# A change to a kernel

A Trainium2 kernel in raw Bass. Each change is traced through the code before it is run; then its result is given, and at the end why.

## The inputs

From the reference program:

~~~python
D_MODEL = 2048
BATCH = 1
SEQ = 256
DEPTH = 1
D_CONV = D_MODEL // 2
CONV_GROUPS = 16
CONV_WIDTH = 3
D_ATTN = D_MODEL - D_CONV
N_HEADS = 8
HEAD_DIM = D_ATTN // N_HEADS
D_MIX = D_CONV + D_ATTN
D_IN = 4 * D_CONV + 4 * D_ATTN
MOBA_BLOCK = 256
MOBA_TOPK = 3
Q_CHUNK = 64
EPS = 1e-6
CTX_LEN = 256
GRID_W = 64
HEAD_DIM_2 = 64
N_Q_HEADS = D_MODEL // (2 * HEAD_DIM_2)
N_KV_HEADS = N_Q_HEADS // 4
ATTN_WIDTH = N_Q_HEADS * HEAD_DIM_2
KV_WIDTH = N_KV_HEADS * HEAD_DIM_2
POOL_WINDOWS = (2, 4, 8, 16)
POOL_GROUPS = len(POOL_WINDOWS)
POOL_WIDTH = D_MODEL - ATTN_WIDTH
POOL_GROUP_DIM = POOL_WIDTH // POOL_GROUPS
MIX_WIDTH = ATTN_WIDTH + POOL_WIDTH
IN_WIDTH = ATTN_WIDTH + 2 * KV_WIDTH + POOL_WIDTH
D_FF = 4 * D_MODEL
WINDOW = 128
BLOCK = 128
ROPE_BASE = 10000.0
N_MOD = 6
NEG_INF = -1e30
_drawn_inputs = setup_inputs
def setup_inputs(seed=0):
    out = dict(first_inputs(seed))
    for name, value in second_inputs(seed + 1).items():
        if name != "x":
            out[name + "_2"] = value
    return out
def setup_inputs(seed=0):
    import zlib
    import numpy as np
    out = dict(_drawn_inputs(seed))
    spreads = {}
    factors = {'ctx_2': 4.045,
     'norm_attn_w_2': 8.0,
     'norm_mlp_w_2': 7.36,
     'attn_sink_2': 8.0,
     'pool_scale_2': 3.065,
     'final_norm_w_2': 2.915}
    for name, (base, spread) in spreads.items():
        noise = np.random.default_rng([zlib.crc32(name.encode()), seed]).standard_normal(out[name].shape)
        drawn = base * np.exp(spread * noise) if base else spread * noise
        out[name] = __import__('jax').numpy.asarray(drawn.astype(out[name].dtype))
    for name, factor in factors.items():
        out[name] = (out[name] * factor).astype(out[name].dtype)
    return out
~~~

## The kernel

This version passes the check below. Parts that the changes do not touch are left out, as marked.

~~~python
from contextlib import ExitStack, contextmanager
import numpy as np
import concourse.bass as bass
from concourse import mybir
ALU = mybir.AluOpType
ACT = mybir.ActivationFunctionType
AX = mybir.AxisListType
F32 = mybir.dt.float32
F32R = mybir.dt.float32r
BF16 = mybir.dt.bfloat16
P = 128
T = 256
D = 2048
KT = D // P
# ... lines 15 to 18 left out
HEADS = 8
CONV_TILES = 8
UNITS_IN, UNITS_OUT = 64, 16
UNITS_KV, UNITS_Q, UNITS_U = 8, 8, 8
MLP_GROUPS = 4
# ... lines 24 to 28 left out
U_MLP = U_OUT2 + UNITS_OUT
UNITS = U_MLP + MLP_GROUPS * 2 * KT
# ... lines 31 to 34 left out
VEC = {}
_at = 0
for _name, _n in (("gain1", 16), ("conv_w", 24), ("conv_gain", 8), ("attn_gain", 8), ("q_gain", 1), ("k_gain", 1),
                  ("norm_attn", 16), ("norm_mlp", 16), ("b_ada", 96), ("pool_scale", 8), ("final", 16),
                  ("c", 16), ("c_ctx", 16)):
    VEC[_name] = _at
    _at += _n
NVEC = _at
ADA_TILES = 96
SH_A, SC_A, G_A, SH_M, SC_M, G_M = range(0, ADA_TILES, KT)
SCALE_LOADS = {U_KV + 2: 1, U_KV + 3: 1, U_KV + 4: 1, U_KV + 5: 1, U_KV + 6: 1, U_KV + 7: 2,
               U_Q: 2, U_Q + 1: 2, U_Q + 2: 2, U_Q + 3: 1}
LAPS = {
    "act w_out": {"nt": 4, "nt_hi": 4, "sqs": 4, "sq_ready": 4, "hi_done": 8},
    "act q": {"p_turned": 4, "p_copied": 4, "hi_done": 4, "values": 2, "nt_hi": 2, "tile": 2, "es_ready": 2, "probs_ready": 8},
    "act up": {"relu_done": 2, "nt_hi": 2, "hi_done": 4},
    "act down": {"hi_done": 4},
    "act last down": {"hi_done": 4, "sqs": 2, "sq_ready": 2},
    "dve w_out": {"seq": 4, "nt_ready": 4, "lo_done": 8, "nt": 4, "inC": 4, "sqs": 4, "sq_added": 4},
    "dve q": {"p_turned": 4, "p_copied2": 4, "rot": 2, "seq": 14, "rope_done": 2, "qr_ready": 2, "nt": 2, "inB": 2, "scores": 8, "negmax_ready": 2, "lo_done": 4, "tile": 2, "probs_scaled": 8},
    "dve w_out_2": {"lo_done": 8, "sqs": 4, "sq_added": 4, "x_hi": 4, "inA": 4},
# ... lines 56 to 62 stand in the diff
        self.base, self.i, self.per, self.local = {}, None, {}, {}
    def value(self, name, back=0):
        v = self.base.get(name, 0) + self.local.get(name, 0) - back
        if self.i is None or not self.per.get(name, 0):
            return v
        return self.i * self.per[name] + v
    def next(self, name, back=0):
        self.local[name] = self.local.get(name, 0) + 1
        return self.value(name, back)
    def _close(self):
        for name, n in self.local.items():
            self.base[name] = self.base.get(name, 0) + n
        self.local = {}
    @contextmanager
    def lap(self, eng, n, name):
        self._close()
# ... lines 79 to 83 left out
        for name, count in per.items():
            self.base[name] = self.base.get(name, 0) + n * count
        self.i, self.per, self.local = None, {}, {}
def program(nc, t_in, out):
    with ExitStack() as ctx:
# ... lines 89 to 92 left out
        resid = sb("resid", [P, KT, T])
# ... lines 94 to 101 left out
        vec = sb("vec", [P, NVEC])
        adav = sb("adav", [P, 2, ADA_TILES])
# ... lines 104 to 106 left out
        ones = sb("ones", [P, P])
# ... lines 108 to 116 left out
        t4 = sb("t4", [P, 4, T])
        sq = sb("sq", [P, 2, T])
# ... lines 119 to 158 left out
        acc = sb("acc", [P, 8192])[:, 0:4096].rearrange("p (k t) -> p k t", k=KT)
# ... lines 160 to 162 left out
        M = ctx.enter_context(nc.psum_tensor("M", [P, 512], F32))
        S = [ctx.enter_context(nc.psum_tensor(f"S{i}", [P, 512], F32)) for i in range(4)]
        BC = M[:, 0:T]
        SUMS = S[1][:, 3 * P:3 * P + 4]
# ... lines 167 to 177 left out
        lo_done = sem("lo_done")
# ... lines 179 to 185 left out
        sq_ready = sem("sq_ready")
        sum_ready = sem("sum_ready")
        sum_taken = sem("sum_taken")
        sq_added = sem("sq_added")
# ... lines 190 to 214 left out
        out_ready, out_sent = sem("out_ready"), sem("out_sent")
# ... lines 216 to 218 left out
        def _(sp):
# ... lines 220 to 226 left out
            def weight(slot, n, first=False):
                row = place(n) if isinstance(n, int) else sp.snap(n)
                if not first:
                    free = n - 3 if isinstance(n, int) else sp.snap(n - 3)
                    sp.wait_ge(lo_done, free)
                src = stream[row] if isinstance(row, int) else stream[bass.ds(row, 1)].rearrange("a p n -> (a p) n")
                sp.dma_start(raw[:, slot, :], src).then_inc(raw_full[slot], 16)
            sp.dma_start(x_tok[:], t_in["x_tok"]).then_inc(tok_in, 16)
            for dst, name in ((vec, "vec"), (ident, "ident"), (ones, "ones")):
                sp.dma_start(dst[:], t_in[name]).then_inc(small_in, 16)
            sp.dma_start(maskb[:], t_in["masks"]).then_inc(small_in, 16)
            sp.dma_start(resid[:], t_in["xT"]).then_inc(resid_in, 16)
            for s in range(RING):
                weight(s, s, first=True)
            sp.dma_start(ctx_tok[:], t_in["ctx_tok"]).then_inc(ctxtok_in, 16)
            def ada_load(row, slot, event=None, value=0):
                if event is not None:
                    sp.wait_ge(event, value)
                sp.dma_start(ada_raw[:, slot].rearrange("p k n -> p (k n)"), ada_w[row]).then_inc(ada_full[slot], 16)
# ... lines 246 to 265 left out
            def weights(first, last):
                with sp.Fori(0, 2 * (last - first) // RING) as i:
                    for j in range(RING):
                        weight(j, i * RING + 2 * first + 8 + j)
            def gate_load(k):
                m, g = divmod(k, 4)
                src = ada_w[5 * KT:6 * KT].rearrange("(n m) p (g c) -> m g p n c", m=4, g=4)[m, g]
                if k > 1:
                    sp.wait_ge(gate_taken, 1 * (k - 1))
                sp.dma_start(ada_raw[:, k % 2], src).then_inc(gate_full[k % 2], 16)
            at = U_OUT2
            for g in range(2):
                weights(at, U_MLP + 2 * KT * g + KT)
                if g == 0:
                    sp.wait_ge(pool_ready, 4)
                    gate_load(0)
                for i in range(8):
                    if 8 * g + i + 1 < KT:
                        gate_load(8 * g + i + 1)
                    at = U_MLP + 2 * KT * g + KT + 2 * i
                    for n in range(2 * at + 8, 2 * at + 12):
                        weight(n % RING, n)
# ... lines 288 to 294 stand in the diff
            return slice(i + add, i + add + 1) if isinstance(i, int) else bass.ds(i + add if add else i, 1)
        class At:
            def __init__(self, base, per=0, i=0):
                self.base, self.per, self.i = base, per, i
            def unit(self, j, add=0, times=1):
                v = (self.base + j) * times + add
                return v if isinstance(self.i, int) and not self.i else self.i * (self.per * times) + v
            def loads(self, j, half):
                v = self.base // 2 + 2 + (2 * j + half) // 4
                return v if isinstance(self.i, int) and not self.i else self.i * (self.per // 2) + v
        @block.gpsimd
        def _(pool):
            pool.memset(neg_half[:], -0.5).then_inc(const_ready, 1)
            pool.memset(ms[:], 1.0).then_inc(const_ready, 1)
            pool.memset(ss[:], 0.0).then_inc(const_ready, 1)
            for t in range(2):
                pool.memset(sqsum[:, t * P:(t + 1) * P], 0.0).then_inc(sq_added, 1)
            pool.wait_ge(sq_added, 2)
# ... lines 313 to 323 left out
            with pool.Fori(0, 3) as i:
                for s in range(4):
                    pool.wait_ge(inC, i * 4 + s + 1)
                    pool.dma_start(ctx_raw[:, s:s + 1], t_in["ctxT"][:, bass.ds(i * 4 + 4 + s, 1)]).then_inc(ctx_full[s], 16)
# ... lines 328 to 339 left out
            pool.memset(acc, 0.0).then_inc(acc_zero, 1)
            power(15)
        @block.tensor
        def _(pe):
            turn = Turns()
            def half_unit(at, j, half, x, ready=None, ready_base=0, extra=0):
                slot = (2 * j + half) % RING
                pe.wait_ge(lo_done, at.unit(j, 1 + half, 2))
                if half == 0 and not (isinstance(at.i, int) and at.base + j < 2):
                    pe.wait_ge(evac_done, at.unit(j, -1))
                bank, wide = G[j % 2][:, 0:T], G[j % 2][:, 0:T + extra]
                for n in range(KT // 2):
                    k = half * KT // 2 + n
                    if ready is not None:
                        pe.wait_ge(ready, ready_base + k + 1)
                    cols = slice(n * P, (n + 1) * P)
                    pe.matmul(wide, hi[:, slot, cols], x[:, k, 0:T + extra], start=(k == 0), stop=False, skip_group_check=True)
                    pe.matmul(wide, lo[:, slot, cols], x[:, k, 0:T + extra], start=False, stop=False, skip_group_check=True)
                    m = pe.matmul(bank, hi[:, slot, cols], x[:, k, T + extra:2 * T + extra], start=False, stop=(k == KT - 1),
                                  skip_group_check=True)
                m.then_inc(w_used, 1)
            def unit(at, j, x, ready=None, ready_base=0, ada=None):
                half_unit(at, j, 0, x, ready, ready_base)
                if ada is not None:
# ... lines 364 to 368 left out
                if ada is not None and ada % KT == 0 and ada > 0:
                    ada_rows(ada)
            def pair_unit(at, j, x, ready=None, ready_base=0):
                pe.wait_ge(lo_done, at.unit(j, 2, 2))
                pe.wait_ge(evac_done, at.unit(j, -1))
                bank = G[j % 2]
                for k in range(KT):
                    slot, n = (2 * j + k // 8) % RING, k % 8
                    if ready is not None:
                        pe.wait_ge(ready, ready_base + k + 1)
                    cols = slice(n * P, (n + 1) * P)
                    pe.matmul(bank[:], hi[:, slot, cols], x[:, k, :], start=(k == 0), stop=False, skip_group_check=True)
                    m = pe.matmul(bank[:, 0:T], lo[:, slot, cols], x[:, k, 0:T], start=False, stop=(k == KT - 1),
                                  skip_group_check=True)
                    if n == 7:
                        m.then_inc(w_used, 1)
            def ada_rows(n):
# ... lines 386 to 392 left out
                for g in range(4):
                    m = pe.matmul(ADA[32 * g:32 * g + 32, :], cpad[:, 4 * (k % 4) + g, 6 - 2 * (k // 4):38 - 2 * (k // 4)], ada_raw[:, slot, g, :],
                                  start=(k == 0), stop=(k == KT - 1), tile_position=(0, 32 * g), skip_group_check=True)
                m.then_inc(ada_used, 1)
            def ada_turn():
                pe.wait_ge(ada_copied, turn.next("block"))
                for m in range(4):
                    x = pe.matmul(ADA[:, 8 * m:8 * m + 8], adas[:, m * P:(m + 1) * P], sel8[:], start=(m == 0), stop=(m == 3),
                                  skip_group_check=True)
                x.then_inc(ada_summed, 1)
            def part_sums(n):
# ... lines 404 to 406 left out
                for m in range(4):
                    x = pe.matmul(PART[:, m:m + 1], part[:, m * P:(m + 1) * P], ones[:, 0:1], start=(m == 0), stop=(m == 3),
                                  skip_group_check=True)
                x.then_inc(part_summed, 1)
            def token_sums(tiles, wait_sq=True):
                if wait_sq:
                    pe.wait_ge(sq_ready, turn.next("sq"))
                n = turn.next("sum", 1)
                if not (isinstance(n, int) and n == 0):
                    pe.wait_ge(sum_taken, n)
                for c, x in enumerate(tiles):
                    m = pe.matmul(SUMS[:, c:c + 1], x, ones[:, 0:1], start=(c == 0), stop=(c == len(tiles) - 1),
                                  skip_group_check=True)
                m.then_inc(sum_ready, 1)
            def broadcast(dst=BC):
                pe.wait_ge(diag_ready, turn.next("norm"))
                pe.matmul(dst, ones[:], diag, start=True, stop=True, skip_group_check=True).then_inc(bc_ready, 1)
            def head_scores():
                pe.wait_ge(qk_ready, turn.next("head"))
                pe.matmul(S[0][:, 0:P], qg[:, 0:P], kn[:, 0:P], start=True, stop=False, skip_group_check=True)
                pe.matmul(S[0][:, 0:P], maskb[:, 0], maskb[:, 1], start=False, stop=False, skip_group_check=True)
                pe.matmul(S[0][:, P:3 * P], qg[:, P:T], kn[:], start=False, stop=False, skip_group_check=True)
                pe.matmul(S[0][:, T:3 * P], maskb[:, 0], maskb[:, 1], start=False, stop=True,
                          skip_group_check=True).then_inc(scores_ready, 1)
                pe.transpose(S[2][:, 0:P], yv[:, 0:P], ident[:])
                pe.transpose(S[2][:, P:T], yv[:, P:T], ident[:]).then_inc(v_turned, 1)
            def head_turn():
                pe.wait_ge(probs_scaled, turn.value("head"))
# ... lines 435 to 437 left out
            def head_values():
                pe.wait_ge(p_copied, turn.value("head"))
                pe.wait_ge(v_copied, turn.value("head"))
                pe.matmul(S[3][:, 0:T], Vt1[:, 0:P], PT1[:, 0:T], start=True, stop=False, skip_group_check=True)
                pe.matmul(S[3][:, P:T], Vt1[:, P:T], PT1[:, T:3 * P], start=False, stop=True,
                          skip_group_check=True).then_inc(head_ready, 1)
            ss0 = [sq[:, 0, 0:P], sq[:, 0, P:T]]
            ss1 = [sq[:, 1, 0:P], sq[:, 1, P:T]]
            ssum = [sqsum[:, 0:P], sqsum[:, P:T]]
            def head_body(h):
                at, prev = At(4 * h), h > 0
# ... lines 449 to 461 left out
                token_sums(ss0 + ss1)
# ... lines 463 to 466 left out
            def conv_body(h):
                at, tail, last = At(4 * h), h == HEADS, h == HEADS + CONV_TILES - 1
# ... lines 469 to 475 left out
                if h == HEADS + 1:
# ... lines 477 to 504 left out
            def out_tiles(n, ks, ready=False):
                at, bank = At(U_OUT1), G[n % 2][:, 0:T]
                for k in ks:
# ... lines 508 to 512 left out
                    m = pe.matmul(bank, hi[:, slot, cols], actB[:, k, T:2 * T], start=False, stop=(k == KT - 1),
                                  skip_group_check=True)
                return m
            for n in range(2):
                pe.wait_ge(lo_done, 2 * (U_OUT1 + n) + 1)
# ... lines 518 to 521 left out
            for n in range(2):
                pe.wait_ge(lo_done, 2 * (U_OUT1 + n) + 2)
# ... lines 524 to 526 left out
            for n in range(2, UNITS_OUT):
                unit(At(U_OUT1), n, actB)
                if n == 5:
                    part_sums(7)
            def total_sums(n):
                pe.wait_ge(sq_added, 2 + 16 * n)
                turn.base["sq"] = turn.value("sq") + 16
                token_sums(ssum, wait_sq=False)
# ... lines 535 to 539 left out
            def rotate(y, evacuated):
                pe.wait_ge(evac_done, evacuated)
                n = turn.next("rot", 1)
                if not (isinstance(n, int) and n == 0):
                    pe.wait_ge(rope_done, n)
                pe.matmul(ROT, rot, y, start=True, stop=True, skip_group_check=True).then_inc(rot_ready, 1)
            at = At(U_KV)
            unit(at, 0, actC, inC)
            total_sums(1)
# ... lines 549 to 570 left out
            def tile_scores(s):
                pe.wait_ge(qr_ready, turn.next("tile"))
                for t in range(2):
                    for h in range(2):
                        rows = slice(64 * h, 64 * h + 64)
                        bank = S[2 * h + t]
                        q = qr[rows, t * P:(t + 1) * P]
                        pe.matmul(bank[:, 0:T], q, kT[rows, s, :], start=True, stop=False, skip_group_check=True)
                        pe.matmul(bank[:, T:2 * T], q, kcT[rows, s, :], start=False, stop=False, skip_group_check=True)
                for t in range(2):
                    for h in range(2):
                        cols = slice(P, T) if t == 0 else slice(0, P)
                        pe.matmul(S[2 * h + t][:, cols], maskb[:, 0], maskb[:, 2 + t], start=False, stop=True,
                                  skip_group_check=True).then_inc(scores_ready, 1)
            def tile_turn():
                for c in ORDER:
                    pe.wait_ge(probs_scaled, turn.next("scaled"))
# ... lines 588 to 590 left out
            def tile_values(s):
                n = turn.next("values")
                pe.wait_ge(p_copied, n * 2 + HEADS)
                pe.wait_ge(p_copied2, n * 2)
                pe.wait_ge(inB, n + (KT - 1))
                pe.wait_ge(rope_done, turn.value("rot"))
                for k in range(4):
                    v = V2 if k < 2 else Vc
                    for h in range(2):
                        g = 128 * s + 64 * h
                        m = pe.matmul(M[64 * h:64 * h + 64, 0:T], v[:, k % 2, g:g + 64], turned[:, h, k, :],
                                      start=(k == 0), stop=(k == 3), tile_position=(0, 64 * h), skip_group_check=True)
                m.then_inc(head_ready, 1)
            def mix(i):
# ... lines 605 to 610 left out
                for m in range(2):
                    for k in range(2):
                        x = pe.matmul(ADA[:, m * T:(m + 1) * T], pool_w[:, 3 - i, k, m * P:(m + 1) * P], pooled[:, k, :],
                                      start=(m == 0 and k == 0), stop=(m == 1 and k == 1), skip_group_check=True)
                x.then_inc(pool_ready, 1)
            def tiles_of(bank, ks, first=False, last=False):
                for k in ks:
# ... lines 618 to 621 left out
                    slot, cols = k // 8, slice(k % 8 * P, (k % 8 + 1) * P)
                    pe.matmul(bank, hi[:, slot, cols], actB[:, k, 0:T], start=(first and k == ks[0]), stop=False, skip_group_check=True)
                    pe.matmul(bank, lo[:, slot, cols], actB[:, k, 0:T], start=False, stop=False, skip_group_check=True)
                    m = pe.matmul(bank, hi[:, slot, cols], actB[:, k, T:2 * T], start=False, stop=(last and k == ks[-1]),
                                  skip_group_check=True)
                return m
            turn.base["scaled"] = HEADS
            at = At(U_Q)
            for s in range(8):
# ... lines 631 to 637 left out
                if s:
                    tile_turn()
                    pe.wait_ge(inB, turn.value("values") + KT)
# ... lines 641 to 655 left out
            at, bank = At(U_OUT2), G[0][:, 0:T]
            pe.wait_ge(lo_done, at.unit(0, 2, 2))
# ... lines 658 to 664 left out
            tiles_of(bank, (8, 9), last=True).then_inc(w_used, 1)
            unit(at, 1, actB)
            with turn.lap(pe, (UNITS_OUT - 2) // 2, "pe w_out_2") as i:
                for j in range(2):
                    unit(At(U_OUT2 + 2, 2, i), j, actB)
# ... lines 670 to 672 left out
            def up_units(laps, base):
                with turn.lap(pe, laps, "pe mlp") as i:
                    for j in range(2):
                        up_unit(At(base, 2, i), j)
            def pair_units(laps, base, x):
                with turn.lap(pe, laps, "pe mlp") as i:
                    for j in range(2):
                        pair_unit(At(base, 2, i), j, x)
            def gate_sums():
                pe.wait_ge(gate_taken, KT)
                for m in range(KT):
                    x = pe.matmul(S[0][:, m:m + 1], gate_part[:, m * P:(m + 1) * P], ones[:, 0:1], start=(m == 0), stop=(m == KT - 1),
                                  skip_group_check=True)
                x.then_inc(gate_summed, 1)
            for g in range(MLP_GROUPS):
                base = U_MLP + 2 * KT * g
                if g == MLP_GROUPS - 1:
                    gate_sums()
                if g == 0:
                    at = At(base)
                    pe.wait_ge(shift_ready, 1)
                    half_unit(at, 0, 0, actU, inA, 2 * KT, extra=2)
                    total_sums(2)
                    half_unit(at, 0, 1, actU, inA, 2 * KT, extra=2)
                    broadcast()
                    up_unit(at, 1)
                    up_units(7, base + 2)
                else:
                    up_units(8, base)
# ... lines 702 to 708 stand in the diff
            turn = Turns()
            def own(event):
                act.wait_ge(event, turn.next(event.name))
            def copy(dst, src):
                return act.activation(dst, src, ACT.Copy)
            def split(at, j, half=1):
                slot = (2 * j + half) % RING
                act.wait_ge(raw_full[slot], at.loads(j, half) * 16)
                act.wait_ge(w_used, at.unit(j, 1 + half, 2))
                copy(hi[:, slot], raw[:, slot]).then_inc(hi_done, 1)
                own(hi_done)
            def evacuated(at, j):
                act.wait_ge(evac_done, at.unit(j, 1))
            def evacuate(at, j, dst, func=ACT.Copy):
                act.wait_ge(w_used, at.unit(j, 2, 2))
                if not (isinstance(at.i, int) and at.base + j < 1):
# ... lines 725 to 731 left out
            def high(dst, src):
                act.wait_ge(nt_ready, turn.next("nt"))
                copy(dst, src).then_inc(nt_hi, 1)
                own(nt_hi)
            def part_load(n, row):
                act.wait_ge(ada_taken, n)
                src = t_in["w_ada"][row] if isinstance(row, int) else t_in["w_ada"][bass.ds(row, 1)].rearrange("a p n -> (a p) n")
                act.dma_start(ada_raw[:, 1].rearrange("p k n -> p (k n)"), src).then_inc(ada_full[1], 16)
            def head_probs():
                act.wait_ge(negmax_ready, turn.next("head"))
# ... lines 742 to 745 left out
            def head_copies():
                act.wait_ge(v_turned, turn.value("head"))
                copy(Vt1, S[2][:, 0:T]).then_inc(v_copied, 1)
                own(v_copied)
                act.wait_ge(p_turned, turn.value("head"))
                copy(PT1, S[1][:, 0:3 * P]).then_inc(p_copied, 1)
                own(p_copied)
            def sums_used():
                n = turn.value("sum")
                if not (isinstance(n, int) and n == 0):
                    act.wait_ge(sum_ready, n)
                turn.next("sum")
            def head_out(dst):
                act.wait_ge(head_ready, turn.value("head"))
# ... lines 760 to 762 left out
                act.activation(sq[:, 0], S[3][:, 0:T], ACT.Square).then_inc(sq_ready, 1)
                own(sq_ready)
            def head_body(n, prev):
                at = At(4 * n)
# ... lines 767 to 769 left out
                if prev is not None:
                    act.wait_ge(qk_ready, turn.value("head", -1))
                evacuate(at, 0, yq)
                split(at, 0)
                if prev is not None:
# ... lines 775 to 778 left out
                if prev is not None:
# ... lines 780 to 782 left out
                act.activation(sq[:, 0], yq, ACT.Square)
                act.activation(sq[:, 1], yk, ACT.Square).then_inc(sq_ready, 1)
                own(sq_ready)
# ... lines 786 to 788 left out
                if prev is not None:
# ... lines 790 to 792 left out
                if prev is not None:
                    act.wait_ge(z_used, turn.value("z_exp"))
# ... lines 795 to 798 left out
            def conv_body(n, tail, i, block=None):
                at = At(4 * n)
                y = y_conv[:, 0:1] if tail else y_conv[:, i:i + 1]
                if block is not None:
# ... lines 803 to 805 left out
                if tail:
                    act.wait_ge(qk_ready, HEADS)
# ... lines 808 to 822 left out
                if tail:
                    head_out(y_attn[:, HEADS - 1:HEADS])
                act.wait_ge(x_new, turn.next("x_new"))
                sums_used()
                act.activation(sq[:, 1:2], y, ACT.Square).then_inc(sq_ready, 1)
                own(sq_ready)
                split(at, 3, 0)
                part_load(2 * n + 1, 2 * KT + 2 * n + 1)
                last = i == CONV_TILES - 1
                if last:
                    ada_copy(1)
                act.wait_ge(z_used, turn.value("z_exp"))
                evacuate(at, 3, yz)
                if not last:
# ... lines 837 to 839 left out
                if last:
# ... lines 841 to 843 left out
                    high(actB[:, 15:16, 0:T], t4[:, 3:4])
            act.wait_ge(const_ready, 5)
            act.wait_ge(tok_in, 16)
            for t in range(2):
                act.activation(W[:, 0:D], x_tok[:, t], ACT.Square, accum_out=ss[:, t:t + 1]).then_inc(act_seq, 1)
                act.wait_ge(act_seq, turn.next("seq"))
# ... lines 850 to 854 left out
            cc = VEC["c"]
            act.activation(sm[:, 0:32], vec[:, cc:cc + 32], ACT.Exp, scale=-1.0).then_inc(c_exp, 1)
            own(c_exp)
            for k in range(KT):
                high(actA[:, k, 0:T], t4[:, k % 4])
            act.wait_ge(ctxtok_in, 16)
            for t in range(2):
                act.activation(W[:, 0:D], ctx_tok[:, t], ACT.Square, accum_out=ss[:, 2 + t:3 + t]).then_inc(act_seq, 1)
                act.wait_ge(act_seq, turn.next("seq"))
            act.dma_start(ada_raw[:, 1].rearrange("p k n -> p (k n)"), t_in["w_ada"][2 * KT]).then_inc(ada_full[1], 16)
            head_body(0, None)
            for n in range(1, HEADS):
# ... lines 867 to 870 left out
            def square(at, j, src):
                n = turn.next("sqs")
                evacuated(at, j)
                act.wait_ge(sq_added, n)
                act.activation(src[0], src[1], ACT.Square).then_inc(sq_ready, 1)
                own(sq_ready)
            def out_body(at, i, ctx_too):
                for j in range(4):
                    u = slice(i * 4 + j, i * 4 + j + 1) if isinstance(i, int) else bass.ds(i * 4 + j, 1)
                    split(at, j, 0)
                    split(at, j)
                    if ctx_too:
                        high(actC[:, u, 0:T], t4[:, 3:4])
                    if not ctx_too:
                        evacuated(at, j)
                        act.activation(actU[:, u, 0:T], resid[:, u], ACT.Copy, scale=scale_m[:, u]).then_inc(x_hi, 1)
                        own(x_hi)
                    square(at, j, (sq[:, j % 2:j % 2 + 1], resid[:, u]))
            with turn.lap(act, 4, "act w_out") as i:
                out_body(At(U_OUT1, 4, i), i, True)
# ... lines 891 to 912 left out
            def turned_copy(back):
                act.wait_ge(p_turned, turn.next("p_turned", 1) * 2 + HEADS + 1)
# ... lines 915 to 921 left out
            def attended(n):
                act.wait_ge(head_ready, turn.next("values"))
# ... lines 924 to 929 left out
            for s in range(8):
# ... lines 931 to 943 left out
                act.wait_ge(negmax_ready, turn.next("tile"))
# ... lines 945 to 966 left out
            copy(actU[:, :, T:T + 1], adav[:, 0, SH_M:SH_M + KT].rearrange("p (k a) -> p k a", a=1)).then_inc(shift_hi, 1)
# ... lines 968 to 970 left out
            for g in range(MLP_GROUPS):
                base = U_MLP + 2 * KT * g
                with turn.lap(act, 8, "act up") as i:
                    for j in range(2):
# ... lines 975 to 979 left out
                        act.activation(t4[:, j], scaled[:, j], ACT.Relu, bias=sm[:, 40 + j:41 + j]).then_inc(relu_done, 1)
                        own(relu_done)
                        act.activation(actB[:, bass.ds(i * 2 + j, 1), 0:T], t4[:, j:j + 1], ACT.Square).then_inc(nt_hi, 1)
                        own(nt_hi)
                last = g == MLP_GROUPS - 1
# ... lines 985 to 994 left out
        def _(dve):
            turn = Turns()
            turn.base[sq_added.name] = 2
            def own(event):
                dve.wait_ge(event, turn.next(event.name))
            BC3 = BC.rearrange("p (a t) -> p a t", a=1)
            CTX_BC3 = CTX_BC.rearrange("p (a t) -> p a t", a=1)
            def seq(ins):
                ins.then_inc(dve_seq, 1)
                dve.wait_ge(dve_seq, turn.next("seq"))
            def tt(dst, a, b, op):
                return dve.tensor_tensor(dst, a, b, op)
            def split(at, j, half=1):
                slot = (2 * j + half) % RING
                dve.wait_ge(hi_done, at.unit(j, 5 + half, 2))
                tt(lo[:, slot], raw[:, slot], hi[:, slot], ALU.subtract).then_inc(lo_done, 1)
                own(lo_done)
            def summed(at, j):
                dve.wait_ge(w_used, at.unit(j, 2, 2))
                dve.wait_ge(evac_done, at.unit(j))
                return G[j % 2][:, 0:T].rearrange("p (a t) -> p a t", a=1)
            def evacuated(at, j):
                dve.wait_ge(evac_done, at.unit(j, 1))
            def low(dst_hi, dst_lo, src, done, tiles=1):
                dve.wait_ge(nt_hi, turn.next("nt"))
                tt(dst_lo, src, dst_hi, ALU.subtract).then_inc(done, tiles)
# ... lines 1021 to 1023 left out
            def diagonal(cols):
                dve.wait_ge(rstd_ready, turn.next("norm"))
# ... lines 1026 to 1029 left out
            def mean_square(src, n, width=2):
                dve.tensor_scalar(ms[:, 0:width], src, 1.0 / n, EPS, ALU.mult, ALU.add).then_inc(ms_ready, 1)
                own(ms_ready)
            def take_sums(dst, src, add=True):
                dve.wait_ge(sum_ready, turn.next("sum"))
                if add:
                    tt(dst, dst, src, ALU.add).then_inc(sum_taken, 1)
                    own(sum_taken)
                else:
                    dve.tensor_copy(dst, src).then_inc(sum_taken, 1)
                    own(sum_taken)
            def norm_tiles(first, n, gain, shift, src=resid):
                for k in range(first, first + n):
# ... lines 1043 to 1046 left out
                    else:
                        seq(ins)
                        dve.tensor_scalar(t4[:, k % 4], t4[:, k % 4], shift(k), None, ALU.add).then_inc(nt_ready, 1)
# ... lines 1050 to 1052 left out
            def col(name, k=0, n=1):
                a = VEC[name]
                return vec[:, a + k:a + k + n] if isinstance(k, int) else vec[:, bass.ds(k + a, n)]
            def silu(dst):
                dve.wait_ge(z_exp, turn.next("z"))
# ... lines 1058 to 1061 left out
            def ada_add(n, block):
                dve.wait_ge(ada_summed, n + 1)
                both = ADA[:, 0:32].rearrange("p (g m r) -> p r m g", m=4, r=2)
                tiles = slice(block * KT, (block + 1) * KT)
# ... lines 1066 to 1070 left out
            def part_take(n):
# ... lines 1072 to 1075 left out
                for m in range(4):
# ... lines 1077 to 1081 left out
                    else:
                        dve.scalar_tensor_tensor(part[:], w, c, part[:], ALU.mult, ALU.add).then_inc(ada_taken, 1)
                        own(ada_taken)
            def part_add(n):
                dve.wait_ge(part_summed, n + 1)
                at = 2 * KT + 4 * n
                tt(adav[:, 0, at:at + 4], PART, col("b_ada", at, 4), ALU.add).then_inc(part_added, 1)
                own(part_added)
            def head_max():
                dve.wait_ge(scores_ready, turn.next("head"))
# ... lines 1092 to 1095 left out
            def head_scale():
                dve.wait_ge(probs_ready, turn.value("head"))
# ... lines 1098 to 1103 left out
            def head_body(n):
# ... lines 1105 to 1119 left out
                dve.wait_ge(sum_taken, turn.value("sum"))
# ... lines 1121 to 1126 left out
                dve.wait_ge(bc_ready, turn.value("norm"))
                dve.scalar_tensor_tensor(kn, yk, col("k_gain"), BC, ALU.mult, ALU.mult).then_inc(qk_ready, 1)
# ... lines 1129 to 1135 left out
            def normed(tiles, z, n):
                bc = BC3.to_broadcast([P, n, T])
                tt(z[:, tiles], z[:, tiles], bc, ALU.mult).then_inc(nt_ready, 1)
                own(nt_ready)
            def conv_body(j):
                at, tail, last = At(4 * HEADS + 4 * j), j == 0, j == CONV_TILES - 1
# ... lines 1142 to 1169 left out
                tt(y, qg.rearrange("p (a t) -> p a t", a=1), yv.rearrange("p (a t) -> p a t", a=1), ALU.mult).then_inc(x_new, 1)
# ... lines 1171 to 1177 left out
                dve.wait_ge(z_used, turn.value("z"))
# ... lines 1179 to 1186 left out
                if j in (1, 2):
                    if j == 1:
                        dve.wait_ge(bc_ready, turn.value("norm"))
# ... lines 1190 to 1196 left out
            for n in range(RING):
                dve.wait_ge(hi_done, n + 1)
                tt(lo[:, n], raw[:, n], hi[:, n], ALU.subtract).then_inc(lo_done, 1)
# ... lines 1200 to 1204 left out
            for r in range(2):
                tt(cpad[:, :, 6 + r], col("c", KT * r, KT), sm[:, KT * r:KT * (r + 1)], ALU.mult).then_inc(c_ready, 1)
# ... lines 1207 to 1221 left out
            dve.wait_ge(sum_taken, turn.value("sum"))
            mean_square(ss[:, 6:8], CONV_TILES * P)
            diagonal(0)
            dve.wait_ge(bc_ready, turn.value("norm"))
# ... lines 1226 to 1232 left out
            dve.wait_ge(z_used, turn.value("z"))
            tt(t4[:, 3:4], t4[:, 2:3], t4[:, 1:2], ALU.mult).then_inc(nt_ready, 1)
            own(nt_ready)
            def add_squares(s):
                dve.wait_ge(sq_ready, turn.next("sqs") + 2 * HEADS + CONV_TILES)
                tt(sqsum[:], sqsum[:], sq[:, s], ALU.add).then_inc(sq_added, 1)
                own(sq_added)
            def modulation_ready():
                ada_add(1, 1)
                for r in range(2):
                    dve.scalar_tensor_tensor(scale_a[:, r], adav[:, r, SC_A:SC_A + KT], 1.0, col("norm_attn", 0, KT), ALU.add,
                                             ALU.mult).then_inc(scale_ready, 1)
                    own(scale_ready)
            def out_lap(at, i, first=False):
                for j in range(4):
                    u = bass.ds(i * 4 + j, 1) if not isinstance(i, int) else slice(i * 4 + j, i * 4 + j + 1)
                    if j == 0 and first:
                        low(actB[:, 15:16, 0:T], actB[:, 15:16, T:2 * T], t4[:, 3:4], inB)
# ... lines 1251 to 1255 left out
                    tt(resid[:, u], resid[:, u], summed(at, j), ALU.add).then_inc(evac_done, 1)
                    dve.wait_ge(ctx_full[j], i * 16 + 16)
                    seq(dve.scalar_tensor_tensor(t4[:, 2:3], ctx_raw[:, j:j + 1], scale_a[:, 1, u], CTX_BC3, ALU.mult, ALU.mult))
                    dve.tensor_scalar(t4[:, 3:4], t4[:, 2:3], adav[:, 1, u], None,
                                      ALU.add).then_inc(nt_ready, 1)
                    own(nt_ready)
                    split(at, j)
                    low(actC[:, u, 0:T], actC[:, u, T:2 * T], t4[:, 3:4], inC)
                    add_squares(j % 2)
            out_lap(At(U_OUT1), 0, True)
            with turn.lap(dve, 3, "dve w_out") as i:
                out_lap(At(U_OUT1 + 4, 4, i), i + 1)
            part_add(7)
            take_sums(ss[:, 8:10], SUMS[:, 0:2], add=False)
            dve.wait_ge(sum_taken, turn.value("sum"))
            mean_square(ss[:, 8:10], D)
            seq(dve.memset(sqsum[:], 0.0))
            at = At(U_KV)
            def scaled_rope(y, dst, done=None):
                dve.wait_ge(rot_ready, turn.next("rot"))
                seq(tt(t2b, y, rope[:, 0], ALU.mult))
                tt(t2a, ROT, rope[:, 1], ALU.mult).then_inc(rope_done, 1)
                own(rope_done)
                dve.wait_ge(rope_done, turn.value("rot"))
                ins = tt(dst, t2a, t2b, ALU.add)
                if done is not None:
                    ins.then_inc(done, 1)
                    own(done)
            for n in range(UNITS_KV):
                split(at, n, 0)
                split(at, n)
                if n == 0:
                    diagonal(0)
                    dve.wait_ge(bc_ready, turn.value("norm"))
                if n < 4:
                    norm_tiles(4 * n, 4, lambda k: scale_a[:, 0, k:k + 1], lambda k: adav[:, 0, SH_A + k:SH_A + k + 1])
# ... lines 1292 to 1295 left out
            def tile_softmax(s):
                for c in ORDER:
                    dve.wait_ge(scores_ready, turn.next("scores") + HEADS)
# ... lines 1299 to 1301 left out
                seq(tt(sm[:, 12:16], sm[:, 32:36], sm[:, 4:8], ALU.subtract))
                dve.tensor_scalar(sm[:, 8:12], sm[:, 4:8], -1.0, None, ALU.mult).then_inc(negmax_ready, 1)
                own(negmax_ready)
            def tile_scale():
                dve.wait_ge(probs_ready, turn.next("tile") * 4 + HEADS)
                dve.wait_ge(es_ready, turn.value("tile"))
                seq(tt(sm[:, 24:28], sm[:, 20:24], sm[:, 16:20], ALU.add))
# ... lines 1309 to 1312 left out
            def window(i):
# ... lines 1314 to 1317 left out
                for m in range(2):
                    src, bufs, width, length = upad2[:, m], (wsA, wsB), 1, T + 2 * PAD
                    while width < w:
                        length -= width
                        dst = bufs[0]
                        seq(tt(dst[:, 0:length], src[:, 0:length], src[:, width:width + length], ALU.add))
# ... lines 1324 to 1326 left out
                    seq(tt(other[:, 0:T], src[:, at0:at0 + T], inv_count[:, g], ALU.mult))
                    ins = tt(pooled[:, m], other[:, 0:T], upad2[:, m, inner], ALU.subtract)
# ... lines 1329 to 1332 left out
            def pool_out(i):
                dve.wait_ge(pool_ready, i + 1)
                for m in range(2):
                    dve.tensor_scalar(t4[:, m], ADA[:, m * T:(m + 1) * T], col("pool_scale", 2 * (3 - i) + m), None,
                                      ALU.mult).then_inc(nt_ready, 1)
                    own(nt_ready)
            def pool_low(i):
                for m in range(2):
                    k = 8 + 2 * (3 - i) + m
                    low(actB[:, k, 0:T], actB[:, k, T:2 * T], t4[:, m], inP)
            def turned_copies():
                for t in range(2):
                    dve.wait_ge(p_turned, turn.next("p_turned") * 2 + HEADS)
# ... lines 1346 to 1351 left out
            at = At(U_Q)
            inner = slice(PAD, PAD + T)
# ... lines 1354 to 1383 left out
            dve.scalar_tensor_tensor(scale_m[:], adav[:, 0, SC_M:SC_M + KT], 1.0, col("norm_mlp", 0, KT), ALU.add,
# ... lines 1385 to 1387 left out
            tt(actU[:, :, T + 1:T + 2], adav[:, 0, SH_M:SH_M + KT].rearrange("p (k a) -> p k a", a=1), actU[:, :, T:T + 1],
               ALU.subtract).then_inc(shift_ready, 1)
            own(shift_ready)
            turn.base["inA"] = 2 * KT - turn.local.get("inA", 0)
            with turn.lap(dve, 4, "dve w_out_2") as i:
                at = At(U_OUT2, 4, i)
                for j in range(4):
                    u = bass.ds(i * 4 + j, 1)
                    split(at, j, 0)
                    dve.scalar_tensor_tensor(resid[:, u], summed(at, j), adav[:, 0, bass.ds(i * 4 + G_A + j, 1)],
                                             resid[:, u], ALU.mult, ALU.add).then_inc(evac_done, 1)
                    split(at, j)
                    dve.wait_ge(x_hi, turn.next("x_hi"))
                    dve.scalar_tensor_tensor(actU[:, u, T + 2:], resid[:, u], scale_m[:, u], actU[:, u, 0:T], ALU.mult,
# ... lines 1402 to 1404 left out
            take_sums(ss[:, 8:10], SUMS[:, 0:2], add=False)
            dve.wait_ge(sum_taken, turn.value("sum"))
            mean_square(ss[:, 8:10], D)
            seq(dve.memset(sqsum[:], 0.0))
            diagonal(0)
            dve.wait_ge(bc_ready, turn.value("norm"))
            seq(dve.tensor_copy(rstd_bc, BC))
            for g in range(MLP_GROUPS):
                base = U_MLP + 2 * KT * g
                with turn.lap(dve, 8, "dve up") as i:
                    for j in range(2):
                        at, u = At(base, 2, i), bass.ds(i * 2 + j, 1)
                        split(at, j, 0)
                        summed(at, j)
                        dve.reduce_sum(sm[:, 40 + j:41 + j], G[j % 2][:, T:T + 2], AX.X)
                        tt(scaled[:, j], G[j % 2][:, 0:T], rstd_bc, ALU.mult).then_inc(evac_done, 1)
                        split(at, j)
# ... lines 1422 to 1443 stand in the diff
                    if g == 0:
                        dve.wait_ge(gate_zero, 1)
                    with turn.lap(dve, 4, "dve gate down") as i:
                        for j in range(4):
                            down(At(base + KT, 4, i), j, bass.ds(i * 4 + j, 1), True, None)
                            if j % 2:
                                slot = j // 2
                                dve.wait_ge(gate_full[slot], i * 16 + 16 * (4 * g + 1))
                                dve.scalar_tensor_tensor(gate_part, ada_raw[:, slot].rearrange("p k n -> p (k n)"),
                                                         gate_c[:, bass.ds(i * 76 + (8 * 38 * g + 38 * slot + 6), 1)], gate_part,
                                                         ALU.mult, ALU.add).then_inc(gate_taken, 1)
                                own(gate_taken)
                elif g < MLP_GROUPS - 1:
                    with turn.lap(dve, 8, "dve down") as i:
                        for j in range(2):
                            down(At(base + KT, 2, i), j, bass.ds(i * 2 + j, 1), True, None)
                else:
                    dve.wait_ge(gate_summed, 1)
                    seq(tt(adav[:, 0, G_M:G_M + KT], S[0][:, 0:KT], col("b_ada", 5 * KT, KT), ALU.add))
# ... lines 1463 to 1479 stand in the diff
    w = w.reshape(2, KT // 2, P, n, P).transpose(3, 0, 2, 1, 4)
    return w.reshape(2 * n, P, HALF)
def _interleave(*parts):
    n = parts[0].shape[0] // 2
    return np.stack([p.reshape(n, 2, P, HALF) for p in parts], axis=1).reshape(-1, P, HALF)
def _tiles(v):
    return v.reshape(-1, P).T
def constants():
    ident = np.eye(P, dtype=np.float32)
    sel = (np.arange(P)[:, None] % 32 == np.arange(2)).astype(np.float32)
    q, k = np.arange(P)[:, None], np.arange(P)[None, :]
    far = np.float32(-1e30)
    masks = np.stack([ident, np.where(k <= q, 0, far), np.where(k + P - q <= 128, 0, far), np.where(q + P - k <= 128, 0, far)], 1)
    half = HD2 // 2
    inv_freq = (np.float32(10000.0) ** (-np.arange(0, half, 2, dtype=np.float32) / np.float32(half))).astype(np.float32)
    pos = np.stack([np.arange(T) // 64, np.arange(T) % 64]).astype(np.float32)
# ... lines 1496 to 1509 left out
def kernel(**inputs):
# ... lines 1511 to 1526 left out
    up, down = a["w_mlp_up_2"][0], a["w_mlp_down_2"][0]
    mlp = []
    for g in range(MLP_GROUPS):
        mlp += [_units(up[:, g * D:(g + 1) * D]), _units(down[g * D:(g + 1) * D])]
# ... lines 1531 to 1534 left out
    vec = np.concatenate([_tiles(a["norm_gain"][0]), conv_w, _tiles(a["conv_out_gain"][0]), _tiles(a["attn_out_gain"][0]),
# ... lines 1536 to 1541 left out
    feed = {
        "stream": stream, "w_ada": w_ada, "vec": vec, "ident": ident, "ones": np.ones((P, P), np.float32), "sel": sel,
# ... lines 1544 to 1558 left out
~~~

## The check

Each version is built for the chip and then run in the instruction-level simulator with its race detector on. The run must end, and the outputs must be finite and agree with the reference within bounds. A version can fail by a data race, a semaphore race, a deadlock, NaN or inf, wrong values, a read of memory that it has not written, or a refusal by the build. The simulator fills memory that was never written with NaN and refuses most reads of bytes that still belong to an earlier tile.

## Change 1, to the kernel above

~~~diff
--- before.py
+++ after.py
@@ -56,7 +56,7 @@
     "dve up": {"relu_done": 2, "seq": 2, "lo_done": 4, "nt": 2, "inB": 2},
     "dve down": {"seq": 2, "lo_done": 4},
     "dve gate down": {"seq": 4, "lo_done": 8, "gate_taken": 2},
-    "dve last down": {"seq": 4, "lo_done": 4, "sqs": 2, "sq_added": 2},
+    "dve last down": {"seq": 6, "lo_done": 4, "sqs": 2, "sq_added": 2},
 }
 class Turns:
     def __init__(self):
@@ -288,7 +288,7 @@
                 at += 2
             weights(at, UNITS - 4)
             for i in range(4):
-                sp.wait_ge(out_ready, 4 * i + 4)
+                sp.wait_ge(out_ready, i + 1)
                 sp.dma_start(out[:, 4 * i:4 * i + 4, :], resid[:, 4 * i:4 * i + 4, :]).then_inc(out_sent, 16)
             sp.wait_ge(out_sent, 64)
         def one(i, add=0):
@@ -702,7 +702,15 @@
                 pair_unit(At(base + KT), 0, actB, inB, KT * (1 + g) + 8)
                 pair_unit(At(base + KT), 1, actB)
                 pair_units(7, base + KT + 2, actB)
-            total_sums(3)
+            pe.wait_ge(sq_added, 1 + 16 * 3)
+            turn.base["sq"] = turn.value("sq") + 15
+            pe.wait_ge(sum_taken, turn.next("sum", 1))
+            for c in range(2):
+                pe.matmul(SUMS[:, c:c + 1], ssum[c], ones[:, 0:1], start=(c == 0), stop=False, skip_group_check=True)
+            pe.wait_ge(sq_ready, turn.next("sq"))
+            for c in range(2):
+                m = pe.matmul(SUMS[:, c:c + 1], ss1[c], ones[:, 0:1], start=False, stop=(c == 1), skip_group_check=True)
+            m.then_inc(sum_ready, 1)
             broadcast()
         @block.scalar
         def _(act):
@@ -1422,22 +1430,24 @@
                         dve.wait_ge(relu_done, turn.next("relu_done"))
                         seq(tt(t4[:, 2 + j], t4[:, j], t4[:, j], ALU.mult))
                         low(actB[:, u, 0:T], actB[:, u, T:2 * T], t4[:, 2 + j:3 + j], inB)
-                def down(at, j, u, splits, gate):
+                def down(at, j, u, splits, gate, final=None, last=False):
                     if splits:
                         split(at, j, 0)
                     second = G[j % 2][:, T:2 * T].rearrange("p (a t) -> p a t", a=1)
+                    if gate is not None:
+                        seq(dve.scalar_tensor_tensor(resid[:, u], acc[:, u], gate, resid[:, u], ALU.mult, ALU.add))
                     if gate is None:
                         seq(tt(acc[:, u], acc[:, u], summed(at, j), ALU.add))
                         tt(acc[:, u], acc[:, u], second, ALU.add).then_inc(evac_done, 1)
                     else:
-                        seq(tt(t4[:, j:j + 1], acc[:, u], summed(at, j), ALU.add))
-                        seq(tt(t4[:, 2 + j:3 + j], t4[:, j:j + 1], second, ALU.add))
-                        dve.scalar_tensor_tensor(resid[:, u], t4[:, 2 + j:3 + j], gate, resid[:, u], ALU.mult,
+                        seq(dve.scalar_tensor_tensor(resid[:, u], summed(at, j), gate, resid[:, u], ALU.mult, ALU.add))
+                        dve.scalar_tensor_tensor(resid[:, u], second, gate, resid[:, u], ALU.mult,
                                                  ALU.add).then_inc(evac_done, 1)
                     if splits:
                         split(at, j)
-                    if gate is not None:
+                    if gate is not None and not last:
                         add_squares(j)
+                        seq(dve.tensor_scalar(resid[:, u], resid[:, u], final, None, ALU.mult))
                 if g == 0:
                     dve.wait_ge(acc_zero, 1)
                 if g < 2:
@@ -1463,17 +1473,20 @@
                     with turn.lap(dve, 7, "dve last down") as i:
                         for j in range(2):
                             down(At(base + KT, 2, i), j, bass.ds(i * 2 + j, 1), True,
-                                 adav[:, 0, bass.ds(i * 2 + G_M + j, 1)])
+                                 adav[:, 0, bass.ds(i * 2 + G_M + j, 1)], vec[:, bass.ds(i * 2 + VEC["final"] + j, 1)])
                     for j in range(2):
                         k = KT - 2 + j
-                        down(At(UNITS - 2), j, slice(k, k + 1), False, adav[:, 0, G_M + k:G_M + k + 1])
+                        down(At(UNITS - 2), j, slice(k, k + 1), False, adav[:, 0, G_M + k:G_M + k + 1],
+                             col("final", k), j == 1)
             take_sums(ss[:, 8:10], SUMS[:, 0:2], add=False)
             dve.wait_ge(sum_taken, turn.value("sum"))
             mean_square(ss[:, 8:10], D)
+            seq(dve.tensor_scalar(resid[:, KT - 1], resid[:, KT - 1], col("final", KT - 1), None, ALU.mult))
             diagonal(0)
             dve.wait_ge(bc_ready, turn.value("norm"))
-            for k in range(KT):
-                dve.scalar_tensor_tensor(resid[:, k], resid[:, k], col("final", k), BC, ALU.mult, ALU.mult).then_inc(out_ready, 1)
+            for b in range(4):
+                tiles = slice(4 * b, 4 * b + 4)
+                tt(resid[:, tiles], resid[:, tiles], BC3.to_broadcast([P, 4, T]), ALU.mult).then_inc(out_ready, 1)
                 own(out_ready)
 def _units(w):
     n = w.shape[1] // P
~~~

### Trace

1. The hunks, in order.
 - LAPS: "dve last down" `seq` goes from 4 to 6.
 - SP: the wait on `out_ready` goes from `4 * i + 4` to `i + 1`.
 - PE: `total_sums(3)` becomes an inline sum. It waits for `sq_added`, `sum_taken` and `sq_ready`, makes four matmuls into `SUMS` (in S[1]), reads `ssum` and `ss1`, and increments `sum_ready`.
 - DVE `down`: resid is built in three in-place steps instead of through t4. The last tile skips `add_squares`; the other tiles are scaled by `final`.
 - DVE tail: `final` and `last` are passed, tile 15 is scaled separately, and there are four broadcast multiplies with one `out_ready` each.

2. Lap count. With a gate, one `down` makes one `seq` for `acc*gate`, one for the `summed` part and one for the `final` scale. That is 3 per j and 6 per lap over two j. The third write of resid goes to `evac_done`, not to `seq`. The constant 6 agrees.

3. Output waits. DVE now increments `out_ready` four times, after tiles 0..3, 4..7, 8..11 and 12..15. SP waits for 1, 2, 3 and 4 before sending the same slices. Each increment sits on the multiply that wrote the slice, so each send is covered.

4. Operands in `down`. `summed` and `second` are each one PSUM input beside an SBUF resid, and the gate is a [P,1] pointer. The Trainium skill's PSUM page allows one PSUM tensor input per VectorE instruction, so this is legal. `vec[:, bass.ds(i*2 + VEC["final"] + j, 1)]` runs over final columns 0..13 for i = 0..6, and `col("final", 14)` serves tile 14. The two read-after-writes on resid are separated by `seq` waits. The final scale of a tile comes after `add_squares`, which waits for `sq_ready`.

5. Could the final scale overtake ScalarE's Square of the same resid tile? `square` has as its source the resid tile after `evacuated`, as in the printed `square`; the calls in last down are left out. The increment of `sq_ready` is on the Square itself, and `add_squares` waits for it before the scale. For tile 15 the scale follows `take_sums`, which needs `sum_ready`, which needs the PE to have passed its `sq_ready` wait. The order holds provided that wait has the right number.

6. Semaphore `sq_added`. Two increments come from the memsets, then 16 for each of the first two sums (18, 34). The last phase now adds 15, reaching 49. The PE waits for `1 + 16 * 3` = 49, so this agrees. ScalarE's last Square waits for `sq_added` at n = 48 if the numbering is contiguous, which is reachable.

7. Semaphore `sq_ready` on the producing side. `add_squares` uses `turn.next("sqs") + 2 * HEADS + CONV_TILES`, so 24 increments precede the three phases of 16. ScalarE's printed increments agree: one per head for q and k, one per `head_out`, one per conv tile. The total over the kernel is 24 + 48 = 72. DVE's last add waits for 71, and the PE must wait for 72.

8. What number does the PE's `turn.next("sq")` give? `value` returns `self.base.get(name) + self.local.get(name) - back` outside a lap. `token_sums` calls `turn.next("sq")`, which raises `local`. The PE's `head_body(h)` has `At(4 * h)`, `h > 0`, and `conv_body(h)` has `h == HEADS`, which are Python integers, and LAPS, printed in full, has no entry that counts "sq". So these calls add to `local["sq"]`, one for each of 24 squares if each has its own sum; the calls in the left-out lines are not visible, but `token_sums(ss0 + ss1)` alone gives 8.

9. First total: `turn.base["sq"] = turn.value("sq") + 16`. With base 0 and local 24, base becomes 40 while local stays 24, since this line does not clear it. The value is then 64, not 40. Does anything fold `local` beforehand? Only `_close` does, through `lap`. Between the conv part and `total_sums(1)` the printed PE code is `for n in range(2)` and `for n in range(2, UNITS_OUT)`, plain Python loops with no lap. The left-out lines there could in principle hold one, but nothing printed suggests it.

10. Afterwards, `turn.lap(pe, ..., "pe w_out_2")` calls `_close`, so base = 40 + 24 = 64 and local is empty. `total_sums(2)` makes base 64 + 16 = 80. The MLP laps leave it at 80. In the old code no later line waited on "sq": `token_sums(ssum, wait_sq=False)` skips it, so the surplus never showed.

11. The new line sets base = 80 + 15 = 95, and `pe.wait_ge(sq_ready, turn.next("sq"))` waits for 96. The producers stop at 72. In general the wait is 2L + 48 for L early calls; it equals 72 only for L = 12, and the 24 separate squares point to L = 24. With L = 8 the wait would be early instead, at 64.

12. Consequence for L = 24: the PE stands at this wait, the last two matmuls do not run, and `sum_ready` lacks its last increment. DVE stands in `take_sums`, `out_ready` stays at 0, and SP waits for 1 for ever.

13. Remaining places. `sum_taken` uses `turn.next("sum", 1)`, whose base is not rewritten, so it closes. The four matmuls share one bank with `start` only on the first and disjoint columns: column 1's first write finds its bit clear and overwrites, then `ss1` accumulates on both, as the Trainium skill's PSUM page states. `sq[:, 1]` has no later writer than tile 15's Square. `BC3.to_broadcast([P, 4, T])` has the form used in `normed`.

14. Weighing: operands, slots and DVE counts close. The PE's wait on `sq_ready` does not: its count includes the early sums twice and asks for 96 of 72. This is met on every schedule unless an unseen lap folded the count. The forecast is a hang at the end of the kernel, with a small chance of a pass through left-out lines.

Verdict before the run: it deadlocks (chance of passing: 17 in 100).

### Result

The version deadlocked.

~~~text
DeadlockException: Deadlock detected!
simulate(): machine quiescent with 19 timeline(s) still parked — deadlock:
  The program has branches, so an instruction said to be still to come may never run.
  Core 0: PE is stuck at I-8929 (Matmult, kernel.py:712): sq_ready (Sem127) is 72 and must be >= 96. Everything found on this core that adds to it has run; ACT I-11666 (Activation, kernel.py:883) is the last in program order.
  Core 0: SP is stuck at I-883 (DMACopy, kernel.py:292): out_ready (Sem177) is 0 and must be >= 1. DVE I-15411 (TensorTensor, kernel.py:1014) would add 1, but comes 8 instructions after I-15399, where DVE is stuck; 3 more instructions would add to it.
  Core 0: DVE is stuck at I-15399 (TensorCopy, kernel.py:1047): sum_ready (Sem128) is 26 and must be >= 27. PE I-8930 (Matmult, kernel.py:712) would add 1, but comes 1 instruction after I-8929, where PE is stuck.
  Core 0: ACT is stuck at I-15425 (EventSemaphore, just after kernel.py:883): barrier_Pool_Activation_PE_DVE_SP_release (Sem97) i
~~~

## Trying a fix

Steps 9 to 11 found this fault: PE stands at `sq_ready` 72 against 96, the surplus 24 entering at `total_sums(1)`. The repair here is to add 16, 16 and 15 to the stored base alone. The `+ 15` line has the same form and is mended too.

~~~diff
--- before.py
+++ after.py
@@ -531,5 +531,5 @@
             def total_sums(n):
                 pe.wait_ge(sq_added, 2 + 16 * n)
-                turn.base["sq"] = turn.value("sq") + 16
+                turn.base["sq"] = turn.base.get("sq", 0) + 16
                 token_sums(ssum, wait_sq=False)
             def turn_values(y, evacuated, copied):
@@ -704,5 +704,5 @@
                 pair_units(7, base + KT + 2, actB)
             pe.wait_ge(sq_added, 1 + 16 * 3)
-            turn.base["sq"] = turn.value("sq") + 15
+            turn.base["sq"] = turn.base.get("sq", 0) + 15
             pe.wait_ge(sum_taken, turn.next("sum", 1))
             for c in range(2):
~~~

The early 24 stay in `local` until a lap folds them once, so 24 + 16 + 16 + 15 gives 71 and `turn.next("sq")` gives 72, which the run reached. ScalarE's last Square is then covered before `ss1` is read. The tail after this wait has not run yet: a race or a wrong value in the scales, the four broadcast multiplies or the output sends could still show. Their printed orders and counts close, so a pass is likely. Chance of passing: 90 in 100.

The patched version passed the check.

The run confirms that the new counts let the kernel end with agreeing outputs; the patched version was not run on a chip. The patch cures the fault: the wait stays, now with the right number, no order is added, and no part of the change is given up. The two edits were not run apart, but by the printed code the one to the `+ 15` line changes no number: the laps before it have emptied `local["sq"]` and nothing printed after them adds to it, so `value` and the base are equal there. The edit in `total_sums` removes the surplus, at its first call. The printed lines show no other place to mend.

## Why change 1 failed

The rule, from `Turns` and the stuck wait: `value` returns base plus `local`, so a line that stores `value` plus a number back into `base` without clearing `local` counts the local part twice, and a wait for more than the producers ever add cannot pass. Before the change `token_sums(ssum, wait_sq=False)` skipped every later wait on that count, which hid the surplus. A chip would be harmed too: by the code, no instruction raises `sq_ready` that far.

The trace in hindsight. The forecast of a deadlock was right. Steps 8 to 11 decided it, by carrying the uncleared `local` through to the last wait. Step 8 rested on left-out lines for the early calls, and steps 9 and 11 left open whether an unseen lap folded the count or L had another value. The printed wait settles this in favour of L = 24, since 2L + 48 = 96. The parks of step 12 also appear in the message. The trace named no second fault, and the patched version keeps the rest of the change and passes.

To carry over. When a change adds a wait on a software-kept semaphore count that earlier code updated but no longer used, recompute the count from its base and local parts and compare it with the increments the producers make up to and including the one the wait must cover.
